# A change to a kernel

A Trainium2 kernel in Tile for eight cores. Each change is traced through the code before it is run; then its result is given, and at the end why.

## The inputs

From the reference program:

~~~python
D_MODEL = 1024
BATCH = 1
SEQ = 1024
DEPTH = 1
GDN_HEADS = 8
GDN_HEAD_DIM = 128
GDN_WIDTH = GDN_HEADS * GDN_HEAD_DIM
CONV_K = 5
GLA_HEADS = 4
GLA_KEY_DIM = D_MODEL // 2
GLA_VAL_DIM = D_MODEL
GLA_HEAD_K = GLA_KEY_DIM // GLA_HEADS
GLA_HEAD_V = GLA_VAL_DIM // GLA_HEADS
GLA_GATE_RANK = 16
GLA_GATE_NORMALIZER = 16.0
CHUNK = 64
NORM_EPS = 1e-6
IN_SIZES = [
    3 * GDN_WIDTH,
    GDN_WIDTH,
    GDN_HEADS,
    GDN_HEADS,
    GDN_HEADS,
    GDN_HEADS,
    GLA_KEY_DIM,
    GLA_KEY_DIM,
    GLA_VAL_DIM,
    GLA_VAL_DIM,
    GLA_GATE_RANK,
    GLA_GATE_RANK,
    D_MODEL,
    D_MODEL,
]
N_IN = int(sum(IN_SIZES))
IN_SPLITS = [int(s) for s in np.cumsum(IN_SIZES)[:-1]]
kernel_name = "bidir_gdn_gla_gated_hybrid"
_drawn_inputs = setup_float32
def setup_float32(seed: int = 0) -> dict:
    key = jax.random.key(0)
    ks = jax.random.split(key, 20)
    L, D = DEPTH, D_MODEL
    def nrm(k, shape, scale):
        return jax.random.normal(k, shape, jnp.float32) * scale
    def dt_bias(k):
        u = jax.random.uniform(k, (L, GDN_HEADS), jnp.float32)
        dt = jnp.exp(u * (math.log(0.1) - math.log(0.001)) + math.log(0.001))
        return dt + jnp.log(-jnp.expm1(-dt))
    def a_log(k):
        return jnp.log(jax.random.uniform(k, (L, GDN_HEADS), jnp.float32, 1.0, 16.0))
    return {
        "x": nrm(ks[0], (BATCH, SEQ, D), 1.0),
        "ln_pre_w": 1.0 + nrm(ks[1], (L, D), 0.02),
        "w_in": nrm(ks[2], (L, D, N_IN), D ** -0.5),
        "conv_w": nrm(ks[3], (L, CONV_K, 3 * GDN_WIDTH), CONV_K ** -0.5),
        "a_log_fwd": a_log(ks[4]),
        "a_log_bwd": a_log(ks[5]),
        "dt_bias_fwd": dt_bias(ks[6]),
        "dt_bias_bwd": dt_bias(ks[7]),
        "gdn_norm_w": 1.0 + nrm(ks[8], (L, GDN_HEAD_DIM), 0.02),
        "w_proj_gdn": nrm(ks[9], (L, GDN_WIDTH, D), GDN_WIDTH ** -0.5),
        "gk_w2_fwd": nrm(ks[10], (L, GLA_GATE_RANK, GLA_KEY_DIM), GLA_GATE_RANK ** -0.5),
        "gk_b2_fwd": nrm(ks[11], (L, GLA_KEY_DIM), 0.01),
        "gk_w2_bwd": nrm(ks[12], (L, GLA_GATE_RANK, GLA_KEY_DIM), GLA_GATE_RANK ** -0.5),
        "gk_b2_bwd": nrm(ks[13], (L, GLA_KEY_DIM), 0.01),
        "gla_norm_w": 1.0 + nrm(ks[14], (L, GLA_HEAD_V), 0.02),
        "w_proj_gla": nrm(ks[15], (L, GLA_VAL_DIM, D), GLA_VAL_DIM ** -0.5),
        "w_out": nrm(ks[16], (L, D, D), D ** -0.5),
        "ln_post_w": 1.0 + nrm(ks[17], (L, D), 0.02),
    }
def setup_float32(seed=0):
    import zlib
    import numpy as np
    out = dict(_drawn_inputs(seed))
    spreads = {}
    factors = {'gdn_norm_w': 21.851,
     'gk_b2_fwd': 25.664,
     'gk_b2_bwd': 26.59,
     'gla_norm_w': 23.866,
     'ln_post_w': 12.016}
    for name, (base, spread) in spreads.items():
        noise = np.random.default_rng([zlib.crc32(name.encode()), seed]).standard_normal(out[name].shape)
        drawn = base * np.exp(spread * noise) if base else spread * noise
        out[name] = __import__('jax').numpy.asarray(drawn.astype(out[name].dtype))
    for name, factor in factors.items():
        out[name] = (out[name] * factor).astype(out[name].dtype)
    return out
def setup_inputs():
    return {k: jnp.asarray(v).astype(jnp.bfloat16) for k, v in setup_float32(0).items()}
~~~

## The kernel

This version passes the check below.

~~~python
import numpy as np
import ml_dtypes
import concourse.bass as bass
import concourse.tile as tile
from concourse import mybir
from concourse.kernels.custom_comms.mesh import (
    tile_mesh_allgather_device,
    tile_mesh_alltoall_device,
)
BF = mybir.dt.bfloat16
F32 = mybir.dt.float32
ACT = mybir.ActivationFunctionType
ALU = mybir.AluOpType
EM40 = float(np.exp(-40.0))
GROUPS = [list(range(8))]
CORES = ("core_a", "core_b", "hbm")
HEADS = ("core_a", "core_b")
def input_shard_spec():
    return {
        "a_log_fwd": (None, CORES),
        "a_log_bwd": (None, CORES),
        "dt_bias_fwd": (None, CORES),
        "dt_bias_bwd": (None, CORES),
        "gk_w2_fwd": (None, None, HEADS),
        "gk_w2_bwd": (None, None, HEADS),
        "gk_b2_fwd": (None, HEADS),
        "gk_b2_bwd": (None, HEADS),
        "gla_norm_w": (None, "hbm"),
    }
def _constants():
    i = np.arange(128)
    le = (i[:, None] <= i[None, :]).astype(np.float32)
    ge = le.T
    gt = (i[:, None] > i[None, :]).astype(np.float32)
    lt = gt.T
    eye = np.eye(128, dtype=np.float32)
    one = np.ones((128, 128), np.float32)
    parts = {}
    cols = []
    at = 0
    def put(name, a):
        nonlocal at
        parts[name] = (at, a.shape[1])
        cols.append(a)
        at += a.shape[1]
    put("eye", eye)
    put("one", one)
    put("le", le)
    put("ge", ge)
    put("gt", gt)
    put("lt", lt)
    mid_f = (i < 64).astype(np.float32)[:, None]
    mid_b = (i >= 64).astype(np.float32)[:, None]
    z1 = np.zeros((128, 1))
    put("trif", np.concatenate([le - mid_f, mid_f, np.ones((128, 1)), 1 - mid_f, z1], 1) / 16)
    put("trib", np.concatenate([ge - mid_b, mid_b, np.ones((128, 1)), 1 - mid_b, z1], 1) / 16)
    put("mean", one / 128)
    put("epsq", one * 1.28e-4)
    c = np.arange(64)
    for k in range(7):
        s = 1 << k
        b, off = c // s, c % s
        put("cmf%d" % k, -((i // s)[:, None] == (2 * b + 1)[None, :]).astype(np.float32))
        put("cmb%d" % k, -((i // s)[:, None] == (2 * b)[None, :]).astype(np.float32))
    return np.concatenate(cols, 1).astype(ml_dtypes.bfloat16), parts
def kernel(tc, ins, outs):
    nc = tc.nc
    arr, parts = _constants()
    cdram = nc.inline_tensor(arr)
    spid = nc.sync.partition_id()
    vpid = nc.vector.partition_id()
    w_in = ins["w_in"]
    x = ins["x"]
    def sigmoid(dst, a, t):
        nc.scalar.activation(a, t, ACT.Exp, scale=-1.0)
        nc.scalar.activation(a, a, ACT.Ln, bias=1.0)
        nc.scalar.activation(dst, a, ACT.Exp, scale=-1.0)
    def after(later, earlier):
        tc.add_manual_dep(
            later.ins, earlier.ins.name,
            mybir.DependencyInfo(mybir.DependencyClass.NoSync, mybir.DependencyReason.DATA), reason="order",
        )
    with (
        tc.sbuf_pool(name="const", bufs=1) as cp,
        tc.sbuf_pool(name="big", bufs=4) as bp,
        tc.sbuf_pool(name="work", bufs=1) as wp,
        tc.sbuf_pool(name="tmp", bufs=2) as tp,
        tc.psum_pool(name="ps", bufs=2) as pp,
        tc.psum_pool(name="pl", bufs=3) as pl_,
        tc.psum_pool(name="pd", bufs=1) as pd_,
        tc.psum_pool(name="pg", bufs=2) as pg_,
    ):
        def ps(dt=F32, shape=None):
            return pp.tile(shape or [128, 512], dt, tag="ps", name="ps")
        def pd(dt=F32, shape=None):
            return pd_.tile(shape or [128, 512], dt, tag="pd", name="pd")
        def pg(dt=F32, shape=None):
            return pg_.tile(shape or [128, 512], dt, tag="pg", name="pg")
        def pl():
            return pl_.tile([128, 512], F32, tag="pl", name="pl")
        def W(name, shape, dt=BF, tag=None):
            return wp.tile(shape, dt, name=name, tag=tag or name)
        SLOT = {
            "diag": "s1", "KC": "s1", "AT": "s2", "gm": "s3", "aT": "s3", "DT": "s4", "ZT": "s4",
            "LT": "s5", "Sg": "s5", "qg": "s6", "kg": "s7", "at": "s8", "kgm": "s9", "gk": "s10", "Ssc": "s10",
            "qe": "s11", "hown": "a", "fin": "a", "ktok": "b", "mgT": "b", "sqk": "c", "oz": "c",
            "vT": "d", "rxa": "d", "qbT": "e", "rb": "e", "kbT": "f", "og": "f", "rT": "g",
        }
        def W4(name, shape):
            return wp.tile(shape, BF, name=name, tag=SLOT[name])
        def W2(name, shape):
            return wp.tile(shape, BF, name=name, tag=SLOT[name])
        def T2(name, shape=None, dt=F32):
            return tp.tile(shape or [128, 512], dt, name=name, tag="t2", bufs=3)
        def TF(name, shape=None, dt=F32):
            return tp.tile(shape or [128, 512], dt, name=name, tag="tf", bufs=3)
        def big(name):
            return bp.tile([128, 8, 1024], BF, name=name, tag="big")
        def f2(a):
            return a.rearrange("p a b -> p (a b)")
        def r4(a):
            return a.rearrange("p (a b) -> p a b", a=4)
        mm = nc.tensor.matmul
        NCST = arr.shape[1]
        cst = cp.tile([128, NCST], BF, name="cst")
        lrow = W("lrow", [8, 128])
        nc.gpsimd.dma_start(lrow[:], ins["ln_pre_w"][0].rearrange("(k p) -> k p", k=8))
        nc.gpsimd.dma_start(cst[:, 0:256], cdram[:, 0:256])
        wt = W("wt", [128, 8, 164])
        wab = W("wab", [128, 8, 32])
        nc.gpsimd.dma_start(wab[:], w_in[0, :, 4096:4128].rearrange("(k p) c -> p k c", p=128))
        nc.gpsimd.dma_start(wt[:, :, 128:160], w_in[0, :, 7200:7232].rearrange("(k p) c -> p k c", p=128))
        def C(name, lo=0, n=None):
            a, w = parts[name]
            return cst[:, a + lo : a + (w if n is None else lo + n)]
        def Cb(name, n):
            return C(name).unsqueeze(1).to_broadcast([128, n, parts[name][1]])
        eye = C("eye")
        nc.scalar.preload_act_table_set("natural_log_exp_and_others")
        x_sb = big("x_sb")
        xv = x[0].rearrange("(n p) d -> p n d", p=128)
        for lo, hi in ((0, 1), (1, 2), (2, 4), (4, 6)):
            nc.sync.dma_start(x_sb[:, lo:hi, :], xv[:, lo:hi, :])
        rows = W("rows", [32, 128])
        nc.vector.memset(rows[:], 0.0)
        wh = bp.tile([128, 8, 7, 128], BF, name="wh", tag="big")
        bases = [
            spid * 128, spid * 128 + 1024, spid * 128 + 2048, spid * 128 + 3072, spid * 128 + 6176,
            (spid // 2) * 128 + 4128, (spid // 2) * 128 + 4640,
        ]
        def load_wh(b):
            nc.sync.dma_start(
                wh[:, :, b, :], w_in[0, :, bass.ds(bases[b], 128)].rearrange("(k p) c -> p k c", p=128)
            )
        nc.sync.dma_start(
            wt[:, :, 0:128], w_in[0, :, bass.ds(spid * 128 + 5152, 128)].rearrange("(k p) c -> p k c", p=128)
        )
        nc.sync.dma_start(x_sb[:, 6:8, :], xv[:, 6:8, :])
        load_wh(1)
        for part in range(3):
            nc.sync.dma_start(
                rows[part * 5 : 5 + part * 5, :], ins["conv_w"][0, :, bass.ds(spid * 128 + part * 1024, 128)]
            )
        nc.sync.dma_start(cst[:, 256:], cdram[:, 256:])
        for b in (0, 2, 3, 4, 5, 6):
            load_wh(b)
        nc.gpsimd.dma_start(rows[15:16, :], ins["gdn_norm_w"][:, :])
        nc.gpsimd.dma_start(rows[16:17, :], ins["gla_norm_w"][:, :])
        srow = W("srow", [1, 4])
        for j, nm in enumerate(["dt_bias_fwd", "dt_bias_bwd", "a_log_fwd", "a_log_bwd"]):
            nc.gpsimd.dma_start(srow[:, j : j + 1], ins[nm][:, :])
        w2 = W("w2", [33, 256])
        nc.vector.memset(w2[:], 0.0)
        nc.gpsimd.dma_start(w2[0:16, 0:128], ins["gk_w2_fwd"][0])
        nc.gpsimd.dma_start(w2[16:32, 128:256], ins["gk_w2_bwd"][0])
        nc.gpsimd.dma_start(w2[32:33, 0:128], ins["gk_b2_fwd"][:, :])
        nc.gpsimd.dma_start(w2[32:33, 128:256], ins["gk_b2_bwd"][:, :])
        wpost = W("wpost", [128, 1024])
        nc.gpsimd.dma_start(wpost[:], ins["ln_post_w"][:, :].to_broadcast([128, 1024]))
        wz = T2("wz", [128, 512], BF)
        nc.vector.memset(wz[:], 0.0)
        t = pl()
        for _ in range(18):
            mm(t[:], wz[:, 0:128], wz[:], start=True, stop=True)
        ss = W("ss", [128, 8], F32)
        rs = W("rs", [128, 8], F32)
        hT = big("hT")
        lnw = W("lnw", [128, 8], F32)
        vtok = W("vtok", [128, 8, 128])
        rtok = W("rtok", [128, 8, 32])
        ab = W("ab", [128, 4, 8], F32)
        diag = W4("diag", [128, 15, 128])
        colT = W("colT", [128, 32], F32)
        u = wp.tile([128, 3, 1028], BF, name="u", tag="w6")
        nc.gpsimd.memset(u[:, :, 0:2], 0.0)
        nc.gpsimd.memset(u[:, :, 1026:1028], 0.0)
        for m in range(4):
            sl = slice(2 * m, 2 * m + 2)
            for n in range(2 * m, 2 * m + 2):
                junk = T2("junk", [128, 1024], BF)
                if n % 2 == 0:
                    nc.scalar.activation(junk[:], x_sb[:, n, :], ACT.Square, accum_out=ss[:, n : n + 1])
                else:
                    sqv = nc.vector.scalar_tensor_tensor(
                        junk[:], x_sb[:, n, :], 1.0, x_sb[:, n, :], op0=ALU.mult, op1=ALU.mult, accum_out=ss[:, n : n + 1]
                    )
            nc.scalar.activation(rs[:, sl], ss[:, sl], ACT.Ln, scale=1.0 / 1024, bias=1e-6)
            nc.scalar.activation(rs[:, sl], rs[:, sl], ACT.Exp, scale=-0.5)
            if m == 0:
                rp = ps(BF, [128, 1024])
                nc.tensor.transpose(rp[:, 0:8], lrow[:], eye[0:8, 0:8])
                lcp = nc.vector.tensor_copy(lnw[:], rp[:, 0:8])
                after(lcp, sqv)
            dg = tp.tile([128, 2, 128], BF, tag="dg", name="dg")
            for z in range(2):
                nc.vector.tensor_scalar(dg[:, z, :], eye, rs[:, 2 * m + z : 2 * m + z + 1], None, op0=ALU.mult)
            for k in range(0, 8, 2):
                tz = (pg, pd)[k // 2 % 2]()
                for kk in range(2):
                    for z in range(2):
                        mm(
                            tz[:, kk * 256 + z * 128 : kk * 256 + (z + 1) * 128],
                            x_sb[:, 2 * m + z, (k + kk) * 128 : (k + kk + 1) * 128], dg[:, z, :], start=True, stop=True,
                        )
                    dst = hT[:, k + kk, m * 256 : (m + 1) * 256]
                    src = tz[:, kk * 256 : (kk + 1) * 256]
                    if kk == 0:
                        hev = nc.vector.tensor_scalar(dst, src, lnw[:, k : k + 1], None, op0=ALU.mult)
                    else:
                        nc.scalar.activation(dst, src, ACT.Copy, scale=lnw[:, k + 1 : k + 2])
            if m == 0:
                wcp = nc.vector.tensor_copy(
                    wt[:, :, 160:164], wab[:].rearrange("p k (g h) -> p k g h", g=4)[:, :, :, bass.ds(vpid, 1)].squeeze(3)
                )
                after(wcp, hev)
            if m == 2:
                rp = ps(BF, [128, 1024])
                nc.tensor.transpose(rp[:, 0:32], rows[:], eye[0:32, 0:32])
                cev = nc.vector.tensor_copy(colT[:], rp[:, 0:32])
                after(cev, hev)
                for j in range(5, 10):
                    nc.vector.tensor_scalar(diag[:, j, :], eye, colT[:, j : j + 1], None, op0=ALU.mult)
            t = ps()
            for j in range(2):
                n = 2 * m + j
                for k in range(8):
                    mm(
                        t[:, j * 164 : j * 164 + 164], hT[:, k, n * 128 : (n + 1) * 128], wt[:, k, :],
                        start=(k == 0), stop=(k == 7),
                    )
            tv = t[:, 0:328].rearrange("p (n c) -> p n c", n=2)
            nc.vector.tensor_copy(ab[:, :, sl].rearrange("p g n -> p n g"), tv[:, :, 160:164])
            nc.vector.tensor_copy(rtok[:, sl, :], tv[:, :, 128:160])
            nc.scalar.activation(vtok[:, sl, :], tv[:, :, 0:128], ACT.Copy)
            t = pl()
            for k in range(8):
                mm(t[:, 0:256], wh[:, k, 1, :], hT[:, k, m * 256 : (m + 1) * 256], start=(k == 0), stop=(k == 7))
            nc.scalar.activation(u[:, 1, 2 + m * 256 : 258 + m * 256], t[:, 0:256], ACT.Copy)
        sp_ = ps()
        mm(sp_[:, 0:4], C("one")[0:1, :], srow[:], start=True, stop=True)
        sc = W("sc", [128, 4], F32)
        nc.vector.tensor_copy(sc[:], sp_[:, 0:4])
        nea = W("nea", [128, 2], F32)
        nc.scalar.activation(nea[:], sc[:, 2:4], ACT.Exp)
        nc.vector.tensor_scalar(nea[:], nea[:], -1.0, None, op0=ALU.mult)
        wga = big("wga")
        nc.sync.dma_start(wga[:], w_in[0, :, 7232:8256].rearrange("(k p) c -> p k c", p=128))
        hown = W2("hown", [128, 8, 128])
        nc.sync.dma_start(hown[:], hT[:, :, bass.ds(spid * 128, 128)])
        x_own = W("x_own", [128, 1024])
        nc.sync.dma_start(x_own[:], x[0, bass.ds(spid * 128, 128), :])
        wgb = big("wgb")
        nc.sync.dma_start(wgb[:], w_in[0, :, 8256:9280].rearrange("(k p) c -> p k c", p=128))
        def proj(b, half, pool):
            t = pool()
            for k in range(8):
                mm(t[:], wh[:, k, b, :], hT[:, k, half * 512 : (half + 1) * 512], start=(k == 0), stop=(k == 7))
            return t
        def uproj(b):
            for half in range(2):
                t = proj(b, half, ps)
                nc.scalar.activation(u[:, b, 2 + half * 512 : 2 + half * 512 + 512], t[:], ACT.Copy)
        gv = W("gv", [128, 4, 8], F32)
        for j in range(2):
            nc.vector.tensor_scalar(gv[:, j, :], ab[:, j, :], sc[:, j : j + 1], None, op0=ALU.add)
        nc.vector.tensor_scalar(gv[:, 2:4, :], ab[:, 2:4, :], -1.0, None, op0=ALU.mult)
        ga_ = W("ga_", [128, 4, 8], F32)
        nc.scalar.activation(ga_[:], gv[:], ACT.Abs)
        nc.scalar.activation(ga_[:], ga_[:], ACT.Exp, scale=-1.0)
        nc.scalar.activation(ga_[:], ga_[:], ACT.Ln, bias=1.0)
        nc.vector.scalar_tensor_tensor(ga_[:], gv[:], 0.0, ga_[:], op0=ALU.max, op1=ALU.add)
        gbf = W("gbf", [128, 2, 8])
        for j in range(2):
            nc.vector.tensor_scalar(gbf[:, j, :], ga_[:, j, :], nea[:, j : j + 1], None, op0=ALU.mult)
        beta = W("beta", [128, 2, 8], F32)
        nc.scalar.activation(beta[:], ga_[:, 2:4, :], ACT.Exp, scale=-1.0)
        kq = W("kq", [128, 8, 2, 128])
        vT = W2("vT", [128, 8, 128])
        def conv(b):
            for half in range(2):
                t = ps()
                for tap in range(5):
                    mm(
                        t[:], diag[:, b * 5 + tap, :], u[:, b, half * 512 + tap : half * 512 + tap + 512],
                        start=(tap == 0), stop=(tap == 4),
                    )
                hs = slice(4 * half, 4 * half + 4)
                th = T2("th")
                sigmoid(th[:], th[:], t[:])
                nc.vector.tensor_tensor(
                    kq[:, hs, 1 - b, :] if b < 2 else vT[:, hs, :], r4(th[:]), r4(t[:]), op=ALU.mult
                )
        conv(1)
        gf = W("gf", [128, 2, 8], F32)
        nc.vector.tensor_copy(gf[:], gbf[:])
        gm = W4("gm", [128, 2, 8, 128])
        nc.gpsimd.tensor_tensor(
            gm[:, 1, :, :], Cb("ge", 8), gf[:, 1, :].unsqueeze(2).to_broadcast([128, 8, 128]), op=ALU.mult
        )
        for n in range(8):
            nc.vector.tensor_scalar(gm[:, 0, n, :], C("le"), gf[:, 0, n : n + 1], None, op0=ALU.mult)
        t = ps()
        for d in range(2):
            for z, nm in enumerate((("le", "gt", "one"), ("ge", "lt", "one"))[d]):
                mm(t[:, (d * 3 + z) * 8 : (d * 3 + z) * 8 + 8], C(nm), gbf[:, d, :], start=True, stop=True)
        eG = W("eG", [128, 2, 3, 8], F32)
        nc.scalar.activation(eG[:].rearrange("p a b c -> p (a b c)"), t[:, 0:48], ACT.Exp)
        DT = W4("DT", [128, 2, 8, 128])
        grp = [(d, half) for half in range(2) for d in range(2)]
        for d, half in grp:
            hs = slice(4 * half, 4 * half + 4)
            t = ps()
            mm(t[:], C(("gt", "lt")[d]), f2(gm[:, d, hs, :]), start=True, stop=True)
            nc.scalar.activation(f2(DT[:, d, hs, :]), t[:], ACT.Exp)
        for j in (0, 1, 2, 3, 4, 10, 11, 12, 13, 14):
            nc.gpsimd.tensor_scalar(diag[:, j, :], eye, colT[:, j : j + 1], None, op0=ALU.mult)
        sqk = W2("sqk", [128, 8, 128])
        for half in range(2):
            hs = slice(4 * half, 4 * half + 4)
            nc.vector.tensor_tensor(sqk[:, hs, :], kq[:, hs, 0, :], kq[:, hs, 0, :], op=ALU.mult)
        t = ps()
        for n in range(8):
            mm(t[:, n : n + 1], sqk[:, n, :], C("one", 0, 1), start=True, stop=True)
        k2 = W("k2", [128, 8], F32)
        rk2 = W("rk2", [128, 8], F32)
        sk2 = W("sk2", [128, 8], F32)
        hp = W("hp", [128, 8], F32)
        nc.gpsimd.memset(hp[:], 0.5)
        nc.vector.tensor_scalar(k2[:], t[:, 0:8], 1e-6, None, op0=ALU.add)
        nc.vector.reciprocal(rk2[:], k2[:])
        nc.gpsimd.tensor_tensor(sk2[:], k2[:], hp[:], op=ALU.pow)
        c0 = W("c0", [128, 2, 8], F32)
        ck = W("ck", [128, 2, 8], F32)
        for d in range(2):
            nc.vector.tensor_tensor(c0[:, d, :], beta[:, d, :], rk2[:], op=ALU.mult)
            nc.vector.tensor_tensor(ck[:, d, :], c0[:, d, :], eG[:, d, 1, :], op=ALU.mult)
        for d, half in grp:
            for n in range(4 * half, 4 * half + 4):
                nc.vector.tensor_scalar(DT[:, d, n, :], DT[:, d, n, :], c0[:, d, n : n + 1], None, op0=ALU.mult)
        LT = W4("LT", [128, 2, 8, 128])
        for half in range(2):
            hs = slice(4 * half, 4 * half + 4)
            t = ps()
            for j in range(4):
                n = 4 * half + j
                mm(t[:, j * 128 : (j + 1) * 128], kq[:, n, 0, :], kq[:, n, 0, :], start=True, stop=True)
            for d in range(2):
                nc.vector.tensor_tensor(LT[:, d, hs, :], r4(t[:]), DT[:, d, hs, :], op=ALU.mult)
                nc.gpsimd.tensor_tensor(DT[:, d, hs, :], DT[:, d, hs, :], Cb(("le", "ge")[d], 4), op=ALU.mult)
        X = {}
        XT = {}
        for d, half in grp:
            X[d, half] = W("X%d%d" % (d, half), [128, 512])
            XT[d, half] = W("XT%d%d" % (d, half), [128, 512])
            nc.gpsimd.tensor_copy(r4(X[d, half][:]), Cb("eye", 4))
            nc.gpsimd.tensor_copy(r4(XT[d, half][:]), Cb("eye", 4))
        def zview(a, s):
            return a.rearrange("p (b z s) -> p z b s", z=2, s=s)
        def cview(a, s):
            return a.rearrange("p (b s) -> p b s", s=s)
        def level(k):
            s = 1 << k
            for half in range(2):
                tt = pl()
                T1s = []
                for d in range(2):
                    z = d
                    t = tt[:, d * 256 : d * 256 + 256]
                    Xa = X[d, half][:]
                    cm = C(("cmf%d", "cmb%d")[d] % k)
                    T1 = tp.tile([128, 512], BF, tag="T%d%d" % (d, half), name="T1")
                    nc.gpsimd.tensor_copy(r4(T1[:]), Cb("eye", 4))
                    T1s.append(T1)
                    T1z = zview(T1[:], s)[:, z]
                    for j in range(4):
                        mm(
                            cview(t[:, j * 64 : (j + 1) * 64], s), LT[:, d, 4 * half + j, :],
                            zview(Xa[:, j * 128 : (j + 1) * 128], s)[:, z], start=True, stop=True,
                        )
                    nc.vector.tensor_tensor(
                        T1z.rearrange("p (j b) s -> p j b s", j=4),
                        t.rearrange("p (j b s) -> p j b s", j=4, s=s),
                        cview(cm, s).unsqueeze(1).to_broadcast([128, 4, 64 // s, s]), op=ALU.mult,
                    )
                for d in range(2):
                    z, zo = d, 1 - d
                    Xa, XTa = X[d, half][:], XT[d, half][:]
                    T1 = T1s[d]
                    Xz = zview(Xa, s)[:, z]
                    T1z = zview(T1[:], s)[:, z]
                    tt = pl()
                    t, t2 = tt[:, 0:256], tt[:, 256:512]
                    if 0 < k < 6:
                        for j in range(4):
                            mm(
                                cview(t[:, j * 64 : (j + 1) * 64], s), XTa[:, j * 128 : (j + 1) * 128],
                                zview(T1[:, j * 128 : (j + 1) * 128], s)[:, z], start=True, stop=True,
                            )
                    XTz = zview(XTa, s)[:, zo]
                    for j in range(4):
                        mm(
                            cview(t2[:, j * 64 : (j + 1) * 64], s), T1[:, j * 128 : (j + 1) * 128],
                            zview(XTa[:, j * 128 : (j + 1) * 128], s)[:, zo], start=True, stop=True,
                        )
                    if k == 0:
                        nc.vector.tensor_tensor(Xz, T1z, Xz, op=ALU.add)
                    elif k < 6:
                        nc.vector.tensor_tensor(Xz, cview(t, s), Xz, op=ALU.add)
                    nc.scalar.activation(XTz, cview(t2, s), ACT.Copy)
        gz = W("gz", [128, 1024])
        zz = W("zz", [128, 1024])
        tga = W("tga", [128, 1024])
        tgb = W("tgb", [128, 1024])
        qbT = W2("qbT", [128, 8, 128])
        kbT = W2("kbT", [128, 8, 128])
        def qk_unit(b, half):
            hs = slice(4 * half, 4 * half + 4)
            t = proj(b, half, pd)
            dst, sc_ = ((qbT, 128.0**-0.5), (kbT, 1.0))[b - 5]
            nc.scalar.activation(f2(dst[:, hs, :]), t[:], ACT.Copy, scale=sc_)
        def silu_unit(b, half):
            dst, col = ((zz, 15), (gz, 16))[b - 3]
            t = proj(b, half, pd)
            th = TF("th")
            hs = slice(half * 512, half * 512 + 512)
            nc.vector.tensor_scalar(dst[:, hs], t[:], colT[:, col : col + 1], None, op0=ALU.mult)
            thb = tp.tile([128, 512], BF, tag="sqf", name="thb", bufs=1)
            sigmoid(thb[:], th[:], t[:])
            nc.vector.tensor_tensor(dst[:, hs], dst[:, hs], thb[:], op=ALU.mult)
        def gate_unit(wg, dst, half):
            t = pd()
            for j in range(4):
                c = half * 512 + j * 128
                for k in range(8):
                    mm(t[:, j * 128 : (j + 1) * 128], wg[:, k, c : c + 128], hown[:, k, :], start=(k == 0), stop=(k == 7))
            th = TF("th")
            sigmoid(dst[:, half * 512 : (half + 1) * 512], th[:], t[:])
        def gla_attn(d):
            tri = ("trif", "trib")[d]
            for half in range(2):
                t = pg()
                for j in range(4):
                    n = 4 * half + j
                    mm(
                        t[:, j * 128 : (j + 1) * 128], gk[:, n, d * 128 : (d + 1) * 128], C(tri, 0, 128),
                        start=True, stop=True,
                    )
                hs = slice(4 * half, 4 * half + 4)
                for dst, src, s in ((qg, qbT, 1.0), (kg, kbT, -1.0)):
                    e = tp.tile([128, 4, 128], BF, tag="eg", name="eg")
                    nc.scalar.activation(f2(e[:]), t[:], ACT.Exp, scale=s)
                    nc.vector.tensor_tensor(dst[:, d, hs, :], src[:, hs, :], e[:], op=ALU.mult)
            msk = ("le", "ge")[d]
            tz = pg(BF, [128, 1024])
            for n in range(8):
                nc.tensor.transpose(tz[:, n * 128 : (n + 1) * 128], kg[:, d, n, :], eye)
            nc.scalar.activation(f2(kgm[:, d, :, :]), tz[:], ACT.Copy)
            for half in range(2):
                t = pg()
                for j in range(4):
                    n = 4 * half + j
                    mm(t[:, j * 128 : (j + 1) * 128], kg[:, d, n, :], qg[:, d, n, :], start=True, stop=True)
                nc.vector.tensor_tensor(at[:, d, 4 * half : 4 * half + 4, :], r4(t[:]), Cb(msk, 4), op=ALU.mult)
        level(0)
        for half in range(2):
            for b in (5, 6):
                qk_unit(b, half)
        rT = W2("rT", [33, 1024])
        nc.gpsimd.memset(rT[32:33, :], 1.0)
        tz = pg(BF, [128, 1024])
        for n in range(8):
            nc.tensor.transpose(tz[0:32, n * 128 : (n + 1) * 128], rtok[:, n, :], eye)
        nc.vector.tensor_copy(rT[0:32, :], tz[0:32, :])
        gk = W4("gk", [128, 8, 256])
        for m in range(4):
            t = pg()
            for j in range(2):
                n = 2 * m + j
                mm(t[:, j * 256 : (j + 1) * 256], rT[:, n * 128 : (n + 1) * 128], w2[:], start=True, stop=True)
            a = TF("sp")
            nc.vector.tensor_scalar(a[:], t[:], -40.0, None, op0=ALU.max)
            nc.scalar.activation(a[:], a[:], ACT.Exp, scale=-1.0)
            nc.scalar.activation(a[:], a[:], ACT.Ln, bias=EM40, scale=EM40)
            nc.vector.scalar_tensor_tensor(
                f2(gk[:, 2 * m : 2 * m + 2, :]), t[:], -40.0, a[:], op0=ALU.min, op1=ALU.subtract
            )
        level(1)
        uproj(0)
        smp = pg()
        for d in range(2):
            tri = ("trif", "trib")[d]
            for n in range(8):
                mm(
                    smp[:, (d * 8 + n) * 4 : (d * 8 + n) * 4 + 4], gk[:, n, d * 128 : (d + 1) * 128], C(tri, 128, 4),
                    start=True, stop=True,
                )
        sm = W("sm", [128, 16, 4], F32)
        nc.vector.tensor_copy(f2(sm[:]), smp[:, 0:64])
        rr = W("rr", [128, 2, 8], F32)
        nc.gpsimd.memset(rr[:], 0.0)
        nc.vector.tensor_tensor(rr[:, 0, 0:7], sm[:, 1:8, 0], sm[:, 0:7, 2], op=ALU.add)
        nc.vector.tensor_tensor(rr[:, 1, 1:8], sm[:, 8:15, 0], sm[:, 9:16, 2], op=ALU.add)
        nc.scalar.activation(f2(rr[:]), f2(rr[:]), ACT.Exp)
        qg = W4("qg", [128, 2, 8, 128])
        kg = W4("kg", [128, 2, 8, 128])
        at = W4("at", [128, 2, 8, 128])
        kgm = W4("kgm", [128, 2, 8, 128])
        Ssc = W4("Ssc", [128, 2, 8, 128])
        level(2)
        conv(0)
        gla_attn(0)
        level(3)
        uproj(2)
        gla_attn(1)
        level(4)
        conv(2)
        qe = W4("qe", [128, 2, 8, 128])
        for d, half in grp:
            hs = slice(4 * half, 4 * half + 4)
            t = ps()
            mm(t[:], C("one"), f2(gm[:, d, hs, :]), start=True, stop=True)
            e = tp.tile([128, 4, 128], BF, tag="eg", name="eg")
            nc.scalar.activation(f2(e[:]), t[:], ACT.Exp)
            nc.gpsimd.tensor_tensor(qe[:, d, hs, :], kq[:, hs, 1, :], e[:], op=ALU.mult)
        level(5)
        sqq = W("sqq", [128, 8, 128])
        aT = W4("aT", [128, 2, 8, 128])
        ktok = W2("ktok", [128, 8, 128])
        VK = wp.tile([128, 8, 3, 128], BF, name="VK", tag="w6")
        KC = W4("KC", [128, 2, 8, 128])
        def prep():
            tz = ps(BF, [128, 1024])
            for n in range(8):
                nc.tensor.transpose(tz[:, n * 128 : (n + 1) * 128], kq[:, n, 0, :], eye)
            nc.scalar.activation(f2(ktok[:]), tz[:], ACT.Copy)
            for d in range(2):
                nc.gpsimd.tensor_tensor(
                    VK[:, :, 2 * d, :], ktok[:], eG[:, d, 0, :].unsqueeze(2).to_broadcast([128, 8, 128]), op=ALU.mult
                )
            tz = ps(BF, [128, 1024])
            for n in range(8):
                nc.tensor.transpose(tz[:, n * 128 : (n + 1) * 128], vT[:, n, :], eye)
            for n in range(8):
                nc.scalar.activation(VK[:, n, 1, :], tz[:, n * 128 : (n + 1) * 128], ACT.Copy, scale=sk2[:, n : n + 1])
            for d in range(2):
                nc.gpsimd.tensor_tensor(
                    KC[:, d, :, :], ktok[:], ck[:, d, :].unsqueeze(2).to_broadcast([128, 8, 128]), op=ALU.mult
                )
            for half in range(2):
                hs = slice(4 * half, 4 * half + 4)
                t = ps()
                for j in range(4):
                    n = 4 * half + j
                    mm(t[:, j * 128 : (j + 1) * 128], kq[:, n, 0, :], kq[:, n, 1, :], start=True, stop=True)
                for d in range(2):
                    nc.vector.tensor_tensor(aT[:, d, hs, :], r4(t[:]), DT[:, d, hs, :], op=ALU.mult)
                nc.gpsimd.tensor_tensor(sqq[:, hs, :], kq[:, hs, 1, :], kq[:, hs, 1, :], op=ALU.mult)
        prep()
        for i in range(7):
            for d in range(2):
                n = i if d == 0 else 7 - i
                nx = n + 1 if d == 0 else n - 1
                t = pg()
                mm(t[:, 0:128], kgm[:, d, n, :], vtok[:, n, :], start=True, stop=(i == 0))
                if i > 0:
                    mm(t[:, 0:128], eye, Ssc[:, d, n, :], start=False, stop=True)
                if d == 0:
                    nc.vector.tensor_scalar(Ssc[:, d, nx, :], t[:, 0:128], rr[:, d, n : n + 1], None, op0=ALU.mult)
                else:
                    nc.scalar.activation(Ssc[:, d, nx, :], t[:, 0:128], ACT.Copy, scale=rr[:, d, n : n + 1])
        level(6)
        UW = W("UW", [128, 2, 8, 256])
        AT = W4("AT", [128, 2, 8, 128])
        ZT = W4("ZT", [128, 2, 8, 128])
        Wm = lambda d, n: UW[:, d, n, 128 * d : 128 * d + 128]
        Um = lambda d, n: UW[:, d, n, 128 - 128 * d : 256 - 128 * d]
        for d, half in ((0, 0), (1, 1), (0, 1), (1, 0)):
            for m in range(2):
                t = ps()
                for j in range(2):
                    n = 4 * half + 2 * m + j
                    mm(
                        t[:, j * 256 : (j + 1) * 256], XT[d, half][:, (2 * m + j) * 128 : (2 * m + j + 1) * 128],
                        f2(VK[:, n, d : d + 2, :]), start=True, stop=True,
                    )
                n = 4 * half + 2 * m
                nc.scalar.activation(f2(UW[:, d, n : n + 2, :]), t[:], ACT.Copy)
            hs = slice(4 * half, 4 * half + 4)
            t = ps()
            for j in range(4):
                n = 4 * half + j
                mm(t[:, j * 128 : (j + 1) * 128], Wm(d, n), KC[:, d, n, :], start=True, stop=True)
            nc.scalar.activation(f2(AT[:, d, hs, :]), t[:], ACT.Copy, scale=-1.0)
        Sg = W4("Sg", [128, 2, 8, 128])
        def step(i, d):
            n = i if d == 0 else 7 - i
            nx = n + 1 if d == 0 else n - 1
            t = pl()
            mm(t[:, 0:128], KC[:, d, n, :], Um(d, n), start=True, stop=(i == 0))
            if i > 0:
                mm(t[:, 0:128], AT[:, d, n, :], Sg[:, d, n, :], start=False, stop=True)
            if i == 0:
                nc.vector.tensor_copy(Sg[:, d, nx, :], t[:, 0:128])
            else:
                nc.vector.scalar_tensor_tensor(
                    Sg[:, d, nx, :], Sg[:, d, n, :], eG[:, d, 2, n : n + 1], t[:, 0:128], op0=ALU.mult, op1=ALU.add
                )
        for i in range(7):
            for d in range(2):
                step(i, d)
        for d, half in ((0, 0), (1, 1), (0, 1), (1, 0)):
            hs = slice(4 * half, 4 * half + 4)
            t = ps()
            for j in range(4):
                n = 4 * half + j
                mm(t[:, j * 128 : (j + 1) * 128], Wm(d, n), aT[:, d, n, :], start=True, stop=True)
            nc.vector.tensor_tensor(ZT[:, d, hs, :], qe[:, d, hs, :], r4(t[:]), op=ALU.subtract)
        for b in (4, 3):
            for half in range(2):
                silu_unit(b, half)
        for wg, dst in ((wga, tga), (wgb, tgb)):
            for half in range(2):
                gate_unit(wg, dst, half)
        wpb = big("wpb")
        nc.sync.dma_start(wpb[:], ins["w_proj_gla"][0].rearrange("(k p) c -> p k c", p=128))
        wpa = big("wpa")
        nc.sync.dma_start(wpa[:], ins["w_proj_gdn"][0].rearrange("(k p) c -> p k c", p=128))
        wo = big("wo")
        nc.sync.dma_start(wo[:], ins["w_out"][0].rearrange("(k p) c -> p k c", p=128))
        og = W2("og", [128, 8, 128])
        ssr = W("ssr", [1, 8, 128], tag="g")
        for half in range(2):
            o = pg()
            for j in range(4):
                n = 4 * half + j
                l_ = [(vtok[:, n, :], at[:, 0, n, :]), (vtok[:, n, :], at[:, 1, n, :])]
                if n > 0:
                    l_.append((Ssc[:, 0, n, :], qg[:, 0, n, :]))
                if n < 7:
                    l_.append((Ssc[:, 1, n, :], qg[:, 1, n, :]))
                for z, (l, r) in enumerate(l_):
                    mm(o[:, j * 128 : (j + 1) * 128], l, r, start=(z == 0), stop=(z == len(l_) - 1))
            sq = tp.tile([128, 512], BF, tag="sqf", name="sqf", bufs=1)
            nc.scalar.activation(sq[:], o[:], ACT.Square)
            nc.vector.tensor_tensor(
                f2(og[:, 4 * half : 4 * half + 4, :]), o[:], gz[:, half * 512 : half * 512 + 512], op=ALU.mult
            )
            t = pg()
            mm(t[0:1, :], C("one", 0, 1), sq[:], start=True, stop=True)
            nc.vector.tensor_copy(f2(ssr[:, 4 * half : 4 * half + 4, :]), t[0:1, :])
        rxb = W("rxb", [128, 8, 128])
        rxs = W("rxs", [1, 8, 128], tag="wt")
        tile_mesh_alltoall_device(tc, rxs[:], ssr[:], replica_groups=GROUPS)
        tile_mesh_alltoall_device(tc, rxb[:], og[:], replica_groups=GROUPS)
        oz = W2("oz", [128, 8, 128])
        for cs in ((2, 3, 4, 5), (0, 1, 6, 7)):
            o = ps()
            for j, n in enumerate(cs):
                l_ = [(Um(0, n), aT[:, 0, n, :]), (Um(1, n), aT[:, 1, n, :])]
                if n > 0:
                    l_.append((Sg[:, 0, n, :], ZT[:, 0, n, :]))
                if n < 7:
                    l_.append((Sg[:, 1, n, :], ZT[:, 1, n, :]))
                for z, (l, r) in enumerate(l_):
                    mm(o[:, j * 128 : (j + 1) * 128], l, r, start=(z == 0), stop=(z == len(l_) - 1))
            sq = tp.tile([128, 512], BF, tag="sq", name="sq")
            nc.scalar.activation(sq[:], o[:], ACT.Square)
            t = pl()
            for z in range(2):
                zs = slice(z * 256, z * 256 + 256)
                n = cs[2 * z]
                mm(t[:, zs], C("epsq"), f2(sqq[:, n : n + 2, :]), start=True, stop=False)
                mm(t[:, zs], C("mean"), sq[:, zs], start=False, stop=True)
            f = T2("f")
            nc.scalar.activation(f[:], t[:], ACT.Ln, bias=1.28e-10)
            fb = tp.tile([128, 512], BF, tag="f2", name="f2")
            nc.scalar.activation(fb[:], f[:], ACT.Exp, scale=-0.5)
            for z in range(2):
                zs = slice(z * 256, z * 256 + 256)
                n = cs[2 * z]
                nc.vector.tensor_tensor(fb[:, zs], fb[:, zs], zz[:, n * 128 : n * 128 + 256], op=ALU.mult)
                nc.vector.tensor_tensor(f2(oz[:, n : n + 2, :]), o[:, zs], fb[:, zs], op=ALU.mult)
        rxa = W2("rxa", [128, 8, 128])
        tile_mesh_alltoall_device(tc, rxa[:], oz[:], replica_groups=GROUPS)
        t = pg()
        rv = rxs[:].rearrange("p (h z) t -> p z h t", z=2)
        for z in range(2):
            mm(t[:], C("one")[0:1, :], rv[:, z, :, :], start=(z == 0), stop=(z == 1))
        f = TF("f")
        nc.scalar.activation(f[:], t[:], ACT.Ln, scale=1.0 / 256, bias=1e-6)
        fb = tp.tile([128, 512], BF, tag="f2f", name="f2f", bufs=1)
        nc.scalar.activation(fb[:], f[:], ACT.Exp, scale=-0.5)
        rb = W2("rb", [128, 8, 128])
        rbv = rb[:].rearrange("p (h z) t -> p z h t", z=2)
        rxv = rxb[:].rearrange("p (h z) t -> p z h t", z=2)
        for z in range(2):
            nc.vector.tensor_tensor(rbv[:, z], rxv[:, z], r4(fb[:]), op=ALU.mult)
        m1 = W("m1", [128, 1024], F32, tag="s6")
        for half in range(2):
            hs = slice(half * 512, half * 512 + 512)
            t = pg()
            for j in range(4):
                c = half * 512 + j * 128
                for k in range(8):
                    mm(t[:, j * 128 : (j + 1) * 128], wpb[:, k, c : c + 128], rb[:, k, :], start=(k == 0), stop=(k == 7))
            nc.vector.tensor_tensor(m1[:, hs], tgb[:, hs], t[:], op=ALU.mult)
        mgT = W2("mgT", [128, 8, 128])
        for half in range(2):
            hs = slice(half * 512, half * 512 + 512)
            t = ps()
            for j in range(4):
                c = half * 512 + j * 128
                for k in range(8):
                    mm(t[:, j * 128 : (j + 1) * 128], wpa[:, k, c : c + 128], rxa[:, k, :], start=(k == 0), stop=(k == 7))
            m2 = T2("m2")
            for z in range(2):
                zs = slice(z * 256, z * 256 + 256)
                c = half * 512 + z * 256
                nc.vector.tensor_tensor(m2[:, zs], tga[:, c : c + 256], t[:, zs], op=ALU.mult)
                nc.vector.tensor_tensor(
                    f2(mgT[:, 4 * half + 2 * z : 4 * half + 2 * z + 2, :]), m2[:, zs], m1[:, c : c + 256], op=ALU.add
                )
        po = [ps(), ps()]
        s2 = W("s2", [128, 2], F32)
        pw = [T2("pw"), T2("pw")]
        for half in range(2):
            hs = slice(half * 512, half * 512 + 512)
            for k in range(8):
                mm(po[half][:], mgT[:, k, :], wo[:, k, hs], start=(k == 0), stop=(k == 7))
            junk = T2("junk", [128, 1024], BF)
            nc.scalar.activation(junk[:, 0:512], po[half][:], ACT.Square, accum_out=s2[:, half : half + 1])
            nc.vector.tensor_tensor(pw[half][:], po[half][:], wpost[:, hs], op=ALU.mult)
        r2 = W("r2", [128, 1], F32)
        nc.vector.tensor_tensor(r2[:], s2[:, 0:1], s2[:, 1:2], op=ALU.add)
        nc.scalar.activation(r2[:], r2[:], ACT.Ln, scale=1.0 / 1024, bias=1e-6)
        nc.scalar.activation(r2[:], r2[:], ACT.Exp, scale=-0.5)
        fin = W2("fin", [128, 1024])
        for h, lo, hi in ((0, 0, 512), (1, 0, 192)):
            nc.vector.scalar_tensor_tensor(
                fin[:, h * 512 + lo : h * 512 + hi], pw[h][:, lo:hi], r2[:], x_own[:, h * 512 + lo : h * 512 + hi],
                op0=ALU.mult, op1=ALU.add,
            )
        nc.scalar.activation(pw[1][:, 192:], pw[1][:, 192:], ACT.Copy, scale=r2[:])
        nc.gpsimd.tensor_tensor(fin[:, 704:], pw[1][:, 192:], x_own[:, 704:], op=ALU.add)
        every = big("every")
        tile_mesh_allgather_device(tc, every[:], fin[:], "R p f -> S p R f", replica_groups=GROUPS)
        nc.sync.dma_start(outs[0][0].rearrange("(r p) f -> p r f", p=128), every[:])
~~~

## The check

Each version is built for the chip and then run in the instruction-level simulator with its race detector on. The run must end, and the outputs must be finite and agree with the reference within bounds. A version can fail by a data race, a semaphore race, a deadlock, NaN or inf, wrong values, a read of memory that it has not written, or a refusal by the build. The simulator fills memory that was never written with NaN and refuses most reads of bytes that still belong to an earlier tile. Tile gives a tile its slot at its first write; tiles of one tag take their slots in the order in which the code first writes them, while other ready work may be reordered; a deadlock over slots is found when the kernel is built.

## Change 1, to the kernel above

~~~diff
--- before.py
+++ after.py
@@ -4,8 +4,14 @@
 import concourse.tile as tile
 from concourse import mybir
 from concourse.kernels.custom_comms.mesh import (
-    tile_mesh_allgather_device,
     tile_mesh_alltoall_device,
+)
+from concourse.kernels.custom_comms.operand import DstId, remote_transfer
+from concourse.libnrt import (
+    TRN2_NUM_CORES_PER_NODE,
+    PhysicalAddress,
+    get_dma_mask_from_physical,
+    logical_to_physical_core_id,
 )
 BF = mybir.dt.bfloat16
 F32 = mybir.dt.float32
@@ -763,5 +769,23 @@
         nc.scalar.activation(pw[1][:, 192:], pw[1][:, 192:], ACT.Copy, scale=r2[:])
         nc.gpsimd.tensor_tensor(fin[:, 704:], pw[1][:, 192:], x_own[:, 704:], op=ALU.add)
         every = big("every")
-        tile_mesh_allgather_device(tc, every[:], fin[:], "R p f -> S p R f", replica_groups=GROUPS)
+        with tc.collective(replica_groups=GROUPS, shared_outs=[every[:]], sems=1) as cc:
+            for arm in tc.SwitchCoreId([mybir.EngineType.Pool], n=4 * TRN2_NUM_CORES_PER_NODE):
+                rank = arm.logical % 8
+                chip = arm.logical - rank
+                phys = [
+                    logical_to_physical_core_id(chip + r, arm.node_id_4 & 1, trn_type="TRN2") for r in range(8)
+                ]
+                masks = [get_dma_mask_from_physical(q, phys[0]) for q in phys]
+                to = PhysicalAddress.from_phys(phys[0])
+                cc.remote_dma_fused(
+                    [
+                        remote_transfer(
+                            dst_ids=[DstId(rid=to.rid, pnc=to.pnc)], dma_engine_mask=masks[rank],
+                            remote_sem=cc.sems[0].sem, src=fin[:], dst=every[:, rank, :],
+                        )
+                    ]
+                )
+                if rank == 0:
+                    cc.wait_inc(cc.sems[0], sum(bin(q).count("1") for q in masks), acquire=[every[:]])
         nc.sync.dma_start(outs[0][0].rearrange("(r p) f -> p r f", p=128), every[:])
~~~

### Trace

1. The diff, hunk by hunk.
   - Imports: `tile_mesh_allgather_device` is removed. `DstId`, `remote_transfer`, `TRN2_NUM_CORES_PER_NODE`, `PhysicalAddress`, `get_dma_mask_from_physical` and `logical_to_physical_core_id` are added.
   - Tail: the allgather of `fin` into `every` is replaced by a collective with one semaphore, a Pool switch on the core id, one remote DMA per core, and a wait under `if rank == 0`. Touched are `every` (tag "big", [128, 8, 1024] BF), `fin` (tag "a", [128, 1024] BF) and `cc.sems[0]`. The last store of `every` to `outs[0][0]` is unchanged.

2. Are all uses of the removed name gone? The allgather had one call site, the removed line. The two imports left from the mesh module are closed by `tile_mesh_alltoall_device`, still called three times. Each added name is used inside the new block. `mybir.EngineType.Pool` comes from the `mybir` import already there.

3. Shapes. `src=fin[:]` is [128, 1024] BF, 2 KiB per partition. `dst=every[:, rank, :]` is [128, 1024] BF at byte offset rank*2048 in the row. Rank 0 covers 0 to 2047, rank 3 covers 6144 to 8191, rank 7 covers 14336 to 16383. The eight slices are disjoint and fill the 16 KiB row. No slice leaves the tile, and dim 0 is the partition on both sides, as the Trainium skill's SBUF page requires.

4. Who receives? `to = PhysicalAddress.from_phys(phys[0])` does not depend on the arm's rank, except through `chip`.
   - Arm with rank 0: `chip = arm.logical`, `phys[0]` is the core itself, and slice 0 goes into its own `every`.
   - Arm with rank 3: `chip = arm.logical - 3`, and `phys[0]` is core 0 of that chip. Slice 3 goes into core 0's `every`.
   - Arm with rank 7: the same, slice 7 into core 0.

   Each arm issues one `remote_transfer` with one `DstId`. In total eight writes happen, all into core 0's SBUF. None names the SBUF of cores 1 to 7.

5. Semaphore count. Sender q uses `masks[rank] = get_dma_mask_from_physical(phys[rank], phys[0])`, and `remote_sem=cc.sems[0].sem` on core 0 is incremented. Core 0 waits for `sum(bin(q).count("1") for q in masks)`, the sum of engine counts over all eight masks.
   - Can the wait be met early by a subset? If each engine of a mask posts one increment, as the DMA page describes participating engines doing, the sum is reached only when every engine of every sender has posted. Sharing one semaphore among eight transfers is then harmless, because the wait asks for the total, not a prefix.
   - Whether a remote DMA posts exactly one increment per mask bit is decided in `remote_dma_fused`, which is not printed. On the printed formula the two sides agree.
   - On cores 1 to 7 nothing increments the semaphore and nothing waits for it, so no hang follows there.

6. May a sender write core 0's `every` before core 0 has given up the old tile of that slot? `shared_outs=[every[:]]` declares the buffer to the collective. The Tile description speaks of a collective's ready signals that peers wait for. The lines that send them are not printed, and no fault is shown here.

7. `fin` before the send. Its writers are the two `scalar_tensor_tensor` calls for columns 0 to 511 and 512 to 703, and the Pool `tensor_tensor` for `fin[:, 704:]`. The three ranges cover all 1024 columns. The remote DMA names `src=fin[:]`, so the tracked dependency covers both engines. No later line writes tag "a", so the source is not overwritten.

8. The reader: `nc.sync.dma_start(outs[0][0].rearrange("(r p) f -> p r f", p=128), every[:])`. It stands outside the `for arm` loop and outside `if rank == 0`, so all eight cores run it.
   - Core 0: the wait with `acquire=[every[:]]` comes first, all eight slices have landed, and the store reads written bytes.
   - Core 1: its arm sends slice 1 to core 0 and does not wait. Its store then reads [128, 8, 1024] of its own `every`. By step 4 no core wrote a byte there.
   - Core 7: the same.

   In the removed code the pattern `"R p f -> S p R f"` delivered all R slices to every destination S.

9. What do those bytes hold on cores 1 to 7? Tag "big" has `bufs=4`. First writes in order are `x_sb`, `wh`, `hT`, `wga`, `wgb`, `wpb`, `wpa`, `wo`, `every`. The ninth tile must take over a slot already used, by an activation or a weight tile. Its bytes are mostly finite data of an earlier tile, so NaN from untouched memory is not what the store would meet. The check refuses most reads of bytes that still belong to an earlier tile, and the read of `every` on core 1 is exactly such a read.

10. Does anything excuse the read? Tile sees `every` as an output of the collective, so the build has a writer in program text and has no reason to object. At run time the writer exists only on core 0. If only core 0's output were compared, wrong values on cores 1 to 7 would go unseen, but the refusal of the stale read does not depend on the comparison. No `output` shard line is printed, so which cores' outputs are compared is not shown.

11. Neighbours on Pool. Before the block stands the `fin[:, 704:]` add, and after it nothing on Pool. The SP store has no counterpart of the Pool wait on cores 1 to 7 beyond the end of the arm. Operand legality: both ends of the remote DMA are SBUF and dtypes match, so there is no cast.

12. Weighing. Shapes, slices and the count on core 0 hold together. The certain finding is step 8: seven cores store an `every` that no transfer fills, on every schedule. The first symptom forecast is the refused read of bytes from an earlier "big" tile. If that read were let through, the finite garbage would appear as wrong values on cores 1 to 7. The remaining chance of a pass lies in only core 0 mattering and the simulator counting the declared shared output as written.

Verdict before the run: it reads memory that it has not written, or goes out of bounds (chance of passing: 22 in 100).

### Result

The version read memory that it had not written, or went out of bounds.

~~~text
concourse.bass_interp.WorkerFailure: Worker process crashed during simulation: 6 (exit code 1)
Worker 6 raised RuntimeError: Attempt to read data for sbuf tensor every_2235 (id: 189) accessed memory that's potentially conflicting with
- wgb_494 (line 124, id: 44)
~~~

## Why change 1 failed

Another version passed the same check. Against the failing version:

~~~diff
--- before.py
+++ after.py
@@ -788,4 +788,5 @@
                 )
                 if rank == 0:
                     cc.wait_inc(cc.sems[0], sum(bin(q).count("1") for q in masks), acquire=[every[:]])
-        nc.sync.dma_start(outs[0][0].rearrange("(r p) f -> p r f", p=128), every[:])
+        with tc.If(spid < 1):
+            nc.sync.dma_start(outs[0][0].rearrange("(r p) f -> p r f", p=128), every[:])
~~~

Every arm sets `to = PhysicalAddress.from_phys(phys[0])`, so eight transfers fill `every[:, rank, :]` on the chip's first core only. No transfer writes the `every` of the other seven. Yet the store `nc.sync.dma_start(outs[0][0].rearrange("(r p) f -> p r f", p=128), every[:])` stands after the arms and runs on all eight.

The wait does not save them. It is announced only under `if rank == 0`. By the settled rules of the tools, a reader after the join waits for the largest count over the arms, and the join pads the other arms up to it. So on cores 1 to 7 the store is released without any data.

Tag "big" has four slots. In order of first write `wgb` is the fifth tile and `every` the ninth, and the message names that pair, so their bytes overlap. Worker 6 reads `every_2235` and meets bytes of `wgb_494`.

The repair's `with tc.If(spid < 1):` leaves the read to the one core that received, which cures it. The deciding rule, that most reads of bytes still belonging to an earlier tile are refused, is stated with the check, and the message shows this read refused.

On a chip (not run) seven cores would store old bytes. Whether anyone reads those outputs is not printed, so the harm is unclear.

The trace in hindsight. The forecast was right. Steps 4, 8 and 9 decided it: one receiver, eight readers, a reused "big" slot.

Step 2 is false at "The two imports left from the mesh module": only one name, `tile_mesh_alltoall_device`, is left there. Step 5 is false at "nothing increments the semaphore and nothing waits for it": the store after the join waits on cores 1 to 7 too, for the largest count, and the join pads their count up to it. Step 11 is false at "no counterpart of the Pool wait": by default `cc.wait_inc` executes nothing, and the store itself waits on all eight cores.

Step 8's claim that the old call delivered "all R slices to every destination S" rested on a body not printed. Steps 5 and 6 left the mask count and the ready signals to unseen lines; the passing version keeps both and ran through in the simulator. Step 10's question, whether anything excuses the read, is settled: the read was refused.

To carry over. When an allgather becomes a gather to one core, check that every later read of the gathered tile runs only on that core; a count announced in one arm is padded at the join and proves no data elsewhere.
